# A change to a kernel

A Trainium2 kernel in raw Bass. Each change is traced through the code before it is run; then its result is given, and at the end why.

## The inputs

From the reference program:

~~~python
D_MODEL = 1024
BATCH = 1
SEQ = 512
DEPTH = 1
CHUNK = 64
EPS = 1e-6
ADA_PARTS = 6
M_HEADS = 4
M_HEAD_DIM = 256
M_WIDTH = M_HEADS * M_HEAD_DIM
CONV_WIDTH = 4
F_BIAS_LO = 3.0
F_BIAS_HI = 6.0
D_HEADS = 4
D_QK_DIM = 128
D_V_DIM = 2 * D_QK_DIM
D_QK_WIDTH = D_HEADS * 2 * D_QK_DIM
D_V_WIDTH = D_HEADS * D_V_DIM
Q_BLOCK = 128
IN_WIDTH = 2 * M_WIDTH + M_WIDTH + M_WIDTH + 2 * M_HEADS + 2 * D_QK_WIDTH + D_V_WIDTH + 2 * D_MODEL
P_HEADS = 8
N_KEYS = 128
N_EXPERTS = N_KEYS * N_KEYS
P_TOPK = 16
P_QUERY_DIM = 256
P_HALF = P_QUERY_DIM // 2
P_TOKEN_BLOCK = 128
kernel_name = "hybrid_mlstm_diffattn_peer_block"
_drawn_inputs = setup_inputs
def setup_inputs(seed: int = 0) -> dict:
    key = jax.random.key(seed)
    ks = jax.random.split(key, 26)
    f32 = jnp.float32
    def nrm(k, shape, scale):
        return jax.random.normal(k, shape, f32) * scale
    def gain(k, width):
        return 1.0 + nrm(k, (DEPTH, width), 0.05)
    f_bias = jnp.linspace(F_BIAS_LO, F_BIAS_HI, M_HEADS, dtype=f32)
    b_if = jnp.concatenate([nrm(ks[9], (DEPTH, M_HEADS), 0.1),
                            f_bias + nrm(ks[10], (DEPTH, M_HEADS), 0.1)], axis=-1)
    return {
        "x": nrm(ks[0], (BATCH, SEQ, D_MODEL), 1.0),
        "c": nrm(ks[1], (BATCH, D_MODEL), 1.0),
        "w_ada": nrm(ks[2], (DEPTH, D_MODEL, ADA_PARTS * D_MODEL), 0.5 * D_MODEL ** -0.5),
        "b_ada": nrm(ks[3], (DEPTH, ADA_PARTS * D_MODEL), 0.01),
        "g_pre_mix": gain(ks[4], D_MODEL),
        "g_post_mix": gain(ks[5], D_MODEL),
        "g_pre_ffn": gain(ks[6], D_MODEL),
        "g_post_ffn": gain(ks[7], D_MODEL),
        "w_in": nrm(ks[8], (DEPTH, D_MODEL, IN_WIDTH), D_MODEL ** -0.5),
        "b_if": b_if,
        "conv_w": nrm(ks[11], (DEPTH, CONV_WIDTH, 2 * M_WIDTH), CONV_WIDTH ** -0.5),
        "conv_b": nrm(ks[12], (DEPTH, 2 * M_WIDTH), 0.01),
        "m_head_gain": gain(ks[13], M_WIDTH),
        "lam_q1": nrm(ks[14], (DEPTH, D_QK_DIM), 0.1),
        "lam_k1": nrm(ks[15], (DEPTH, D_QK_DIM), 0.1),
        "lam_q2": nrm(ks[16], (DEPTH, D_QK_DIM), 0.1),
        "lam_k2": nrm(ks[17], (DEPTH, D_QK_DIM), 0.1),
        "d_head_gain": gain(ks[18], D_V_WIDTH),
        "w_br_m": nrm(ks[19], (DEPTH, M_WIDTH, D_MODEL), M_WIDTH ** -0.5),
        "w_br_d": nrm(ks[20], (DEPTH, D_V_WIDTH, D_MODEL), D_V_WIDTH ** -0.5),
        "w_out": nrm(ks[21], (DEPTH, D_MODEL, D_MODEL), D_MODEL ** -0.5),
        "w_query": nrm(ks[22], (DEPTH, D_MODEL, P_HEADS * P_QUERY_DIM), D_MODEL ** -0.5),
        "sub_keys": nrm(ks[23], (DEPTH, P_HEADS, 2, N_KEYS, P_HALF), P_HALF ** -0.5),
        "expert_u": nrm(ks[24], (DEPTH, N_EXPERTS, D_MODEL), D_MODEL ** -0.5),
        "expert_v": nrm(ks[25], (DEPTH, N_EXPERTS, D_MODEL), (P_HEADS * P_TOPK) ** -0.5),
    }
def setup_inputs(seed=0):
    import zlib
    import numpy as np
    out = dict(_drawn_inputs(seed))
    spreads = {}
    factors = {'g_post_ffn': 4.135, 'conv_b': 7.845}
    for name, (base, spread) in spreads.items():
        noise = np.random.default_rng([zlib.crc32(name.encode()), seed]).standard_normal(out[name].shape)
        drawn = base * np.exp(spread * noise) if base else spread * noise
        out[name] = jnp.asarray(drawn.astype(out[name].dtype))
    for name, factor in factors.items():
        out[name] = (out[name] * factor).astype(out[name].dtype)
    return out
~~~

## The kernel

This version passes the check below. Parts that the changes do not touch are left out, as marked.

~~~python
import math
from contextlib import ExitStack
import numpy as np
import concourse.bass as bass
from concourse import mybir
F32 = mybir.dt.float32
F32R = mybir.dt.float32r
U32 = mybir.dt.uint32
ALU = mybir.AluOpType
ACT = mybir.ActivationFunctionType
AX_X = mybir.AxisListType.X
P = 128
D = 1024
T = 512
KD = D // P
NT = T // P
EPS = 1e-6
HEADS = 4
DH = 256
# ... lines 20 to 22 left out
PH = 8
NK = 128
TOPK = 16
HALVES = 2
GC = 256
# ... lines 28 to 34 left out
def wait(eng, sem, value):
    if isinstance(value, int) and value <= 0:
        return
    eng.wait_ge(sem, value)
# ... lines 39 to 53 left out
class Alloc:
    sems = []
    def __init__(self, nc, tag):
        self.nc, self.tag, self.stack = nc, tag, ExitStack()
# ... lines 58 to 62 left out
    def sb(self, name, shape, dt=F32):
        return self.stack.enter_context(self.nc.sbuf_tensor(f"{self.tag}_{name}", shape, dt))
    def ps(self, name, shape, dt=F32):
        return self.stack.enter_context(self.nc.psum_tensor(f"{self.tag}_{name}", shape, dt))
    def sem(self, name):
        Alloc.sems.append(self.nc.alloc_semaphore(f"{self.tag}_{name}"))
        return Alloc.sems[-1]
    def block(self):
        return self.stack.enter_context(self.nc.Block())
def recycle_semaphores(nc, keep):
    nc.clear_and_free_semaphores([sem for sem in Alloc.sems if sem not in keep])
# ... lines 74 to 79 left out
def ada_columns(eng_sum, w_cols, silu_c, acc, step_done, count0, late=None):
    for k in range(KD):
        if late is not None and k == KD // 2:
            eng_sum.wait_ge(late, 16)
# ... lines 84 to 90 left out
def head_block(nc, con, slots, A, x_src, hi, lo):
# ... lines 92 to 94 left out
    with Alloc(nc, "head") as al:
# ... lines 96 to 101 left out
        acc = [al.sb(f"acc{i}", [P, GC]) for i in range(2)]
        row = [al.sb(f"row{i}", [1, GC]) for i in range(2)]
        x = al.sb("x", [P, NT, D])
        junk = al.sb("junk", [P, D])
# ... lines 106 to 111 left out
        rows_in, rows_b_in, consts, cols_ready, silu_ready = map(
            al.sem, ("rows_in", "rows_b_in", "consts", "cols_ready", "silu_ready"))
        a_turned, b_turned = al.sem("a_turned"), al.sem("b_turned")
        landed = [al.sem(f"landed{i}") for i in range(groups)]
        late = [al.sem(f"late{i}") for i in range(2)]
        x_in = [al.sem(f"x_in{i}") for i in range(NT)]
        acc_step, row_done, row_kept, summed_up, ada_done, scale_done, lam_in, lam_prod, lam_sum, lam_exp, lam_done = map(
            al.sem, ("acc_step", "row_done", "row_kept", "summed_up", "ada_done", "scale_done", "lam_in", "lam_prod", "lam_sum",
                     "lam_exp", "lam_done"))
        summed, meaned, powed, normed, act_normed, turned, modded, hi_done, lo_done, w_hi, w_lo = map(
            al.sem, ("summed", "meaned", "powed", "normed", "act_normed", "turned", "modded", "hi_done", "lo_done",
                     "w_hi", "w_lo"))
        block = al.block()
        def rows(eng, dst, r, src, n, sem):
            eng.dma_start(dst[r:r + n, :], src.rearrange("(r p) -> r p", p=P)).then_inc(sem, 16)
        @block.sync
        def _(sp):
# ... lines 129 to 146 left out
            for half, sems in enumerate(([landed[g] for g in PAIRS_OF[LAST]], late)):
                ks = slice(half * KD // 2, (half + 1) * KD // 2)
                for g, sem in zip(PAIRS_OF[LAST], sems):
                    sp.dma_start(raw[:, g, ks], w_ada_of(g)[:, ks]).then_inc(sem, 16)
# ... lines 151 to 169 left out
        def _(pe):
# ... lines 171 to 173 left out
            def dots(i):
# ... lines 175 to 177 left out
                for k in range(KD):
                    if g == PAIRS_OF[LAST][0] and k == KD // 2:
                        pe.wait_ge(late[0], 16)
# ... lines 181 to 240 left out
        def _(act):
            rows(act, rows_b, R_CONVW, A["conv_w"][0].rearrange("w c -> (w c)"), 64, rows_b_in)
            rows(act, rows_b, R_MGAIN, A["m_head_gain"][0], 8, rows_b_in)
            rows(act, rows_b, R_DGAIN, A["d_head_gain"][0], 8, rows_b_in)
# ... lines 245 to 257 left out
            for t in range(NT):
# ... lines 259 to 263 left out
                act.activation(junk[:], x[:, t], ACT.Square, accum_out=ss[:, t:t + 1]).then_inc(summed, 1)
# ... lines 265 to 289 left out
        def _(dve):
# ... lines 291 to 294 left out
            dve.tensor_scalar(ms[:], ss[:], 1.0 / D, EPS, ALU.mult, ALU.add).then_inc(meaned, 1)
# ... lines 296 to 306 left out
            def sums(p):
# ... lines 308 to 311 left out
                ada_columns(dve, raw[:, g], con.silu_c, acc[p % 2][:], acc_step, KD * (p - 1),
                            late[1] if p == LAST else None)
            def scales(p):
                dve.wait_ge(summed_up, p + 1)
                for at in (2 * p, KD + 2 * p):
                    dve.tensor_tensor(con.ada[:, at:at + 2], ps_ada[:, at:at + 2], con.cols_a[:, at:at + 2],
# ... lines 318 to 350 left out
class Slots:
    def __init__(self, al):
        self.whi = self.wlo = None
        self.raw = [al.sb(f"raw{i}", [P, KD, GC]) for i in range(2)]
        self.landed = [al.sem(f"landed{i}") for i in range(2)]
        self.loads = 0
    def rounded(self, al):
        self.whi, self.wlo = [[al.sb(f"{n}{i}", [P, KD, GC], F32R) for i in range(2)] for n in ("whi", "wlo")]
def project_block(nc, tag, slots, sections, make, ada=None, following=None, before=1, parts=False, begun=(), begun_k=0, closing=None,
                  between=None, third_here=False, third_next=False):
    with Alloc(nc, tag) as al:
# ... lines 362 to 366 left out
        part_hi, part_lo = al.sem("part_hi"), al.sem("part_lo")
        w_hi, w_lo, units = al.sem("w_hi"), al.sem("w_lo"), al.sem("units")
        freed = [al.sem(f"freed{i}") for i in range(4)]
        al.freed, al.banks = freed, bank
        empty_vector, empty_scalar = make(al)
        if ada:
            con, A, ada0, from_group, to_group = ada
            w_ada = A["w_ada"]
            ada_w, acc = al.sb("ada_w", [P, KD, GC]), [al.sb(f"ada_acc{i}", [P, GC]) for i in range(2)]
            ps_ada = al.ps("ps_ada", [P, 512])
            ada_in, acc_step, summed_up, ada_done = map(al.sem, ("ada_in", "acc_step", "summed_up", "ada_done"))
        plan, g0, u0 = [], 0, 0
        for kind, groups, load, operand in sections:
            per = {"T": 2, "N": 4}[kind]
            plan.append((kind, groups, load, operand, g0, u0, per))
# ... lines 382 to 430 left out
        def _(pe):
            def ada_sums(n, s):
                pe.wait_ge(acc_step, KD * (n + 1))
                for m in range(2):
                    mm = pe.matmul(ps_ada[:, bass.ds(2 * n + m, 1)],
                                   acc[s][:, m * P:(m + 1) * P], con.ones[:, 0:1], start=True, stop=True)
# ... lines 437 to 481 left out
        def view(eng):
            for sec, (kind, groups, load, operand, gb, ub, per) in enumerate(plan):
                for it in pairs(eng, groups // 2, True, sec == len(plan) - 1):
                    for s in range(2):
# ... lines 486 to 498 left out
                        if ada and from_group <= gb < to_group and eng is nc.vector:
# ... lines 500 to 502 left out
                            ada_columns(eng, ada_w, con.silu_c, acc[s][:], acc_step, KD * n)
# ... lines 504 to 544 left out
class Aside:
    GROUPS, UNITS = 4, 8
    def __init__(self, al, slots, load, hT, dst, bank):
        self.slots, self.load, self.hT, self.dst, self.bank = slots, load, hT, dst, bank
        self.base = 16 * slots.loads
        slots.loads += self.GROUPS // 2
        self.whi, self.wlo = slots.whi, slots.wlo
        self.hi_done, self.lo_done, self.unit_done, self.unit_kept = map(
            al.sem, ("aside_hi_done", "aside_lo_done", "unit_done", "unit_kept"))
# ... lines 554 to 584 left out
def mlstm_inputs_block(nc, con, slots, A, hT, qk, v, out_gate, gates, begun):
# ... lines 586 to 588 left out
    def load_gates(sp):
        sp.wait_ge(g["zeroed"], 1)
        for at, col in ROWS_OF:
            sp.dma_start(g["raw"][:, :, at:at + HEADS],
# ... lines 593 to 603 left out
    def make(al):
        acc = [al.sb(f"acc{i}", [P, T]) for i in range(2)]
        conv, silu_done = al.sem("conv"), al.sem("silu_done")
# ... lines 607 to 609 left out
        for n in ("zeroed", "landed", "cut", "done"):
            g[n] = al.sem(f"gate_{n}")
        def vector(dve, units_of, units):
# ... lines 613 to 616 left out
            for sec, it, s, c, u, bank, freed in units_of:
# ... lines 618 to 625 left out
                if sec == 0:
                    ch = 4 * it + 2 * s + c
                    wait(dve, silu_done, ch - 1)
                    dve.tensor_scalar(acc[c][:], bank[:], con.cols_b[:, bass.ds(R_CONVW + 48 + ch, 1)],
                                      con.cols_a[:, bass.ds(R_CONVB + ch, 1)], ALU.mult, ALU.add).then_inc(conv, 1)
                    for j in range(1, CONV):
                        dve.wait_ge(conv, 3 * ch + j)
                        op = dve.scalar_tensor_tensor(
                            out=acc[c][:, j:], in0=bank[:, 0:T - j],
                            scalar=con.cols_b[:, bass.ds(R_CONVW + 16 * (3 - j) + ch, 1)],
                            in1=acc[c][:, j:], op0=ALU.mult, op1=ALU.add)
# ... lines 637 to 640 left out
        def scalar(act, units_of, units):
            for sec, it, s, c, u, bank, freed in units_of:
                if sec == 0:
                    act.wait_ge(freed, it + 1)
                    act.activation(qk[:, bass.ds(4 * it + 2 * s + c, 1), :], acc[c][:].rearrange("p (a t) -> p a t", a=1),
# ... lines 646 to 656 left out
def mlstm_block(nc, con, slots, load, hT, sg, following, qk, v, out_gate, pre, y_hi, y_lo):
# ... lines 658 to 668 left out
    with Alloc(nc, "mlstm") as al:
# ... lines 670 to 677 left out
        cell, junk = al.sb("cell", [P, NT, DH]), al.sb("junk", [P, DH])
# ... lines 679 to 684 left out
        gb_kept = al.sem("gb_kept")
        ps_n = [al.ps(f"ps_n{i}", [P, T]) for i in range(NT)]
        (act_pre, dve_pre, ones_done, cols_t, col_done, floor_done, gb_done, ex_done, ee_done, mask_done, s_done,
         pt_done, pv_done, den_done, cell_done, ss_done, ms_done, pow_done, y_done, tr_done, tmp_done, hi_done,
         lo_done) = map(al.sem, (
# ... lines 690 to 697 left out
        def _(act):
# ... lines 699 to 713 left out
            for n in range(N + LATE):
# ... lines 715 to 719 left out
                for h in behind(n, 1):
                    for j in range(NT):
                        act.wait_ge(cell_done, NT * h + j + 1)
                        wait(act, ss_done, NT * h + j)
                        act.activation(junk[:], cell[:, j], ACT.Square, accum_out=ss[:, j:j + 1]).then_inc(ss_done, 1)
# ... lines 725 to 800 left out
        def _(dve):
# ... lines 802 to 833 left out
            def cells(h):
                dve.wait_ge(floor_done, 1)
                dve.wait_ge(pv_done, NT * (h + 1))
                for j in range(NT):
                    dve.tensor_tensor(pos[:, j:j + 1], ps_n[j][:, DH:DH + 1], floor[:, j, h:h + 1],
                                      ALU.max).then_inc(den_done, 1)
                dve.wait_ge(den_done, 9 * h + 4)
                for j in range(NT):
                    dve.scalar_tensor_tensor(out=den[:, j:j + 1], in0=ps_n[j][:, DH:DH + 1], scalar=-1.0,
                                             in1=pos[:, j:j + 1], op0=ALU.mult, op1=ALU.max).then_inc(den_done, 1)
                dve.wait_ge(den_done, 9 * h + 8)
                dve.reciprocal(rden[:], den[:]).then_inc(den_done, 1)
                dve.wait_ge(den_done, 9 * h + 9)
                wait(dve, y_done, NT * h)
                for j in range(NT):
                    dve.tensor_scalar(cell[:, j], ps_n[j][:, 0:DH], rden[:, j:j + 1], None,
                                      ALU.mult).then_inc(cell_done, 1)
            exponents(0)
            for n in range(N + LATE):
# ... lines 853 to 878 left out
                for h in behind(n, 0):
                    cells(h)
    return ps_s
def gated_branch_block(nc, tag, slots, load, y, sg, merged, following, begun, m_hl=None, ada=None, closing=None):
# ... lines 883 to 891 left out
    def make(al):
        prod = [al.sb(f"prod{i}", [P, T]) for i in range(2)]
        added, m_hi_done, m_lo_done, sig_done = map(al.sem, ("added", "m_hi_done", "m_lo_done", "sig_done"))
# ... lines 895 to 939 left out
def attention_block(nc, con, slots, load, hT, sg, following, qk, v, y_hi, y_lo):
# ... lines 941 to 950 left out
    with Alloc(nc, "attn") as al:
# ... lines 952 to 955 left out
        junk = al.sb("junk", [P, DH])
# ... lines 957 to 962 left out
        (s_done, masked, max_done, nb_done, p_done, rs_done, w_done, p1_done, a_done, at_done, awt_done, o_done,
         ss_done, ms_done, pow_done, y_done, tr_done, hi_done, lo_done) = map(al.sem, (
# ... lines 965 to 1021 left out
        def _(act):
            def norm(n):
# ... lines 1024 to 1032 left out
                act.activation(junk[:], ps_o[n % 2], ACT.Square, accum_out=ss[n % 2][:]).then_inc(ss_done, 1)
# ... lines 1034 to 1112 left out
def finish_block(nc, con, slots, A, m_hl, y, x, late_w, x_src, x1, kept_rows, hi, lo, begun):
# ... lines 1114 to 1117 left out
    w_hi_of, w_lo_of = [[own[0], own[1], late[0], late[1]] for own, late in zip((slots.whi, slots.wlo), late_w)]
    cols = lambda g: slice(g * GC, (g + 1) * GC)
    tokens = lambda t: slice(t * P, (t + 1) * P)
    with Alloc(nc, "fin") as al:
# ... lines 1122 to 1124 left out
        row_a, row_b = al.sb("row_a", [P, D]), al.sb("row_b", [P, D])
        h1 = al.sb("h1", [P, D])
# ... lines 1127 to 1130 left out
        h = [con.late[:, :, i * P:(i + 1) * P] for i in range(2)]
# ... lines 1132 to 1135 left out
        freed, x_in = [al.sem(f"freed{i}") for i in range(4)], [al.sem(f"x_in{i}") for i in range(NT)]
        (w_hi, w_lo, units, sq_done, diag_done, spread, row_done, sum_done, ms_done, pow_done, x1_done, ss2_done,
         turner_done, turned, modded, high_done, low_done, back, h0_kept, stored) = map(al.sem, (
# ... lines 1139 to 1141 left out
        cut_hi, cut_lo = al.sem("cut_hi"), al.sem("cut_lo")
        PIECES = [slice(k, k + 2) for k in range(0, KD, 2)]
# ... lines 1144 to 1146 left out
        def _(sp):
# ... lines 1148 to 1158 left out
            sp.dma_start(kept_rows[0], row_b[:]).then_inc(stored, 16)
            sp.wait_ge(h0_kept, 4)
            sp.dma_start(kept_rows[1], h1[:]).then_inc(stored, 16)
# ... lines 1162 to 1235 left out
        def _(act):
# ... lines 1237 to 1242 left out
            def keep_row(n):
                act.wait_ge(spread, n + 1)
                row = row_a if n < 2 else row_b
# ... lines 1246 to 1251 left out
            def square_tile(t):
                act.wait_ge(x1_done, t + 1)
                wait(act, ss2_done, t)
                junk = h1 if t < NT - 1 else row_a
                act.activation(junk[:], x[:, t], ACT.Square, accum_out=ss2[:, t:t + 1]).then_inc(ss2_done, 1)
# ... lines 1257 to 1268 left out
            for n, ks in enumerate(PIECES):
                act.activation(w_hi_of[1][:, ks], raw[1][:, ks],
                               ACT.Copy).then_inc(cut_hi if n < len(PIECES) - 1 else w_hi, 1)
# ... lines 1272 to 1293 left out
            for half in range(2):
                keep_h(h1, 1, half)
# ... lines 1296 to 1298 left out
        def _(dve):
# ... lines 1300 to 1315 left out
            def mean(kind, t):
# ... lines 1317 to 1323 left out
                dve.tensor_scalar(ms[kind][:, t:t + 1], src[:, t:t + 1], 1.0 / D, EPS, ALU.mult,
# ... lines 1325 to 1346 left out
            for n, ks in enumerate(PIECES):
                dve.wait_ge(*((cut_hi, n + 1) if n < len(PIECES) - 1 else (w_hi, 1)))
                dve.tensor_tensor(w_lo_of[1][:, ks], raw[1][:, ks], as_f32(w_hi_of[1][:, ks]),
                                  ALU.subtract).then_inc(cut_lo if n < len(PIECES) - 1 else w_lo, 1)
# ... lines 1351 to 1378 left out
class Consts:
    def __init__(self, al):
        self.ident, self.ones = al.sb("ident", [P, P]), al.sb("ones", [P, P])
        self.iota, self.pow_half = al.sb("iota", [P, P]), al.sb("pow_half", [P, 8])
        self.cols_a, self.cols_b = al.sb("cols_a", [P, NROWS_A]), al.sb("cols_b", [P, NROWS_B])
        self.silu_c, self.ada = al.sb("silu_c", [P, KD]), al.sb("ada", [P, 48])
        self.lam_cols, self.lam = al.sb("lam_cols", [P, 4]), al.sb("lam", [P, 1])
        self.gate_bias = al.sb("gate_bias", [HEADS, 2])
        self.scale_a, self.scale_b = al.sb("scale_a", [P, KD]), al.sb("scale_b", [P, KD])
        self.h0 = al.sb("h0", [P, D])
        self.sel = self.h0[0:HEADS, 0:HEADS * P].rearrange("q (h c) -> q h c", h=HEADS)
        self.late = al.sb("late", [P, KD, TD])
        self.gate_a, self.gate_b = al.sb("gate_a", [P, KD]), al.sb("gate_b", [P, KD])
def mixer(nc, con, slots, A, hT, x1, kept_rows, begun):
# ... lines 1393 to 1422 left out
    with Alloc(nc, "fin_y") as af:
        y, x_rows = af.sb("y", [P, NT, D]), af.sb("x", [P, NT, D])
        late_w = [[af.sb(f"late_{n}{i}", [P, KD, GC], F32R) for i in range(2)] for n in ("whi", "wlo")]
        af.sb("m", [P, 2 * KD, T])
        return finish_block(nc, con, slots, A, m_hl, y, x_rows, late_w, x, x1, kept_rows, *hT, begun_out)
U_RING, G_TOK = 4, 4
NG = 2
# ... lines 1430 to 1437 stand in the diff
        self.flat, self.taken = flat, 0
    def part(self, a, b, dt=F32):
        ap = self.flat[:, self.taken:self.taken + a * b]
        self.taken += a * b
        if dt != F32:
            ap = ap.bitcast(dt)
# ... lines 1444 to 1449 stand in the diff
        self.lists = [lists[:, 2 * t * HC * TOPK:2 * (t + 1) * HC * TOPK] for t in range(NT)]
        self.sc = [al.sb(f"sc{i}", [P, NT * HALVES, NK]) for i in range(2)]
        self.struck = al.sb("struck", [P, NT * HALVES, NK])
        self.kept, self.found, self.searched = map(al.sem, ("kept", "found", "searched"))
        self.top, self.ix = zip(*[self.views(x) for x in self.lists])
    @staticmethod
# ... lines 1456 to 1487 stand in the diff
def query_block(nc, con, slots, ring, A, hT, begun):
    with Alloc(nc, "query") as al:
        raw, landed, base = slots.raw, slots.landed, 16 * slots.loads
# ... lines 1491 to 1498 stand in the diff
        freed = [al.sem(f"freed{i}") for i in range(4)]
        keys_in, w_hi, w_lo, units, turned, keys_kept, scored = map(al.sem, (
            "keys_in", "w_hi", "w_lo", "units", "turned", "keys_kept", "scored"))
# ... lines 1502 to 1504 left out
        def _(sp):
            for i in range(2):
                half = A["sub_keys"][0][i * PH // 2:(i + 1) * PH // 2]
                sp.dma_start(keys[i][:], half.rearrange("h c n d -> n (h c) d")).then_inc(keys_in, 16)
            for g in range(2, PH):
                wait(sp, w_lo, g - 2)
                sp.dma_start(raw[g % 2][:], load(sp, g // 2, g % 2)).then_inc(landed[g % 2], 16)
            for m in range(U_RING):
                sp.wait_ge(w_lo, PH - 2 + m // 2)
                ring.load_u(sp, A, m)
        @block.gpsimd
        def _(pool):
            for g in range(1, PH):
# ... lines 1518 to 1520 left out
        def _(pe):
# ... lines 1522 to 1536 left out
            def scores(h):
                for c in range(HALVES):
                    pe.wait_ge(freed[(2 * h + c) % 4], h // 2 + 1)
                for q in range(2):
                    wait(pe, rt.kept, 2 * (h - 2) + q + 1)
# ... lines 1542 to 1548 left out
            for q in range(4):
                for m in range(4):
                    mm = pe.transpose(ps[q][:, m, :], keys[q // 2][:, 4 * (q % 2) + m, :], con.ident[:])
                mm.then_inc(turned, 1)
            for g in range(1, PH):
# ... lines 1554 to 1557 left out
            scores(PH - 1)
        @block.scalar
        def _(act):
            def keep_scores(h):
                for q in range(2):
                    act.wait_ge(scored, 2 * h + q + 1)
                    wait(act, rt.searched, h - 1)
                    act.activation(rt.sc[h % 2][:, 4 * q:4 * q + 4, :], ps[2 * (h % 2) + q][:],
                                   ACT.Copy).then_inc(rt.kept, 1)
            for g in range(PH):
                if g + 1 < PH:
# ... lines 1569 to 1577 left out
            keep_scores(PH - 1)
        @block.vector
        def _(dve):
# ... lines 1581 to 1583 left out
            for h in range(PH - LATE_HEADS):
                for piece in range(PIECES):
                    rt.search(dve, h, piece)
    return rt
class Ring:
    def __init__(self, al, slots):
        self.tile = [slots.raw[i // 2][:, (i % 2) * KD // 2:(i % 2 + 1) * KD // 2, :].rearrange("p k n -> p (k n)")
                     for i in range(U_RING)]
        self.u_in, self.v_in = [[al.sem(f"{n}{i}") for i in range(U_RING)] for n in ("u_in", "v_in")]
    def load_u(self, sp, A, n):
        s = n % U_RING
        sp.dma_start(self.tile[s], A["expert_u"][n * P:(n + 1) * P, :]).then_inc(self.u_in[s], 16)
    def load_v(self, sp, A, n):
# ... lines 1597 to 1609 stand in the diff
        g, c = r // SLOTS, r % SLOTS
# ... lines 1611 to 1622 stand in the diff
        g, c, k = r // SLOTS, r % SLOTS, r % KEPT
        act.wait_ge(self.dot_done, r + 1)
        act.activation(self.raw[:, k:k + 1], self.dots[:, k:k + 1], ACT.Gelu).then_inc(self.raw_done, 1)
        act.wait_ge(self.raw_done, r + 1)
        act.activation(self.coef[:, k:k + 1], self.raw[:, k:k + 1], ACT.Copy,
# ... lines 1628 to 1634 stand in the diff
        else:
            dve.wait_ge(self.acc_done, r)
            dve.scalar_tensor_tensor(out=acc, in0=v, scalar=self.coef[:, k:k + 1], in1=acc,
                                     op0=ALU.mult, op1=ALU.add).then_inc(self.acc_done, 1)
PAIR_BLOCKS = (0, 0, 1, 16), (16, 1, 4, 8), (40, 4, 8, 4), (56, 8, 16, 1)
# ... lines 1640 to 1647 stand in the diff
    at = [[] for n in range(NEXP)]
    for s in range(R_STEPS):
        at[FIRST_ROUTE + s * 2 // 3].append((0, s))
    for j in range(2 * R_STEPS):
        at[FIRST_SLOT - 1 + j * 3 // 2].append((1 + j // R_STEPS, j % R_STEPS))
    return at
def slots_of_steps():
    at, r = [[] for n in range(NEXP)], 0
    for n in range(FIRST_SLOT, NEXP):
        if n >= S0 or (n - FIRST_SLOT) % 3 != 2:
            at[n].append(r)
            r += 1
    return at
ROUTE_AT, IN_AT = route_steps(), slots_of_steps()
AFTER = IN_AT[-1][-1] + 1
class RouteSpace:
    def __init__(self, wide, main, rest):
        self.pick = wide.part(SLOTS, TOPK)
        self.cand, self.cand2 = main.part(PH, PAIRS), main.part(PH, PAIRS)
        self.ixf = main.part(HC, TOPK)
        self.best, self.bpos = main.part(PH, TOPK), main.part(PH, TOPK, U32)
        self.eg, self.ge = main.part(PH, TOPK), main.part(PH, TOPK)
        self.rank = [main.part(PH, TOPK) for c in range(HALVES)]
        self.shifted = [rest.part(PH, TOPK, U32) for i in range(3)]
        self.gsum, self.ginv = rest.part(1, PH)[:, 0, :], rest.part(1, PH)[:, 0, :]
def experts(nc, con, ring, rt, A, x1, kept_rows, lists1, dst):
    with Alloc(nc, "xp") as al:
        big = al.sb("w", [P, NK * TD])
        w = big[:].rearrange("p (n t) -> p n t", t=TD)
        cells = lambda a, b: big[:, a * TD:b * TD]
# ... lines 1678 to 1692 stand in the diff
        key = [[(rest if o == 3 else early).part(PH, TOPK) for c in range(HALVES)] for o in range(NT)]
        chunk = lambda ap: ap.rearrange("p (h k) -> p h k", h=PH)
        gate = [chunk(got.gate[0]), early.part(PH, TOPK), early.part(PH, TOPK), chunk(got.gate[1])]
        top, ix = [[views[t] for t in (0, 2, 3)] for views in (rt.top, rt.ix)]
        top.append(again_top)
        ix.append(again_ix)
# ... lines 1699 to 1702 left out
        ps_g = [b[:].rearrange("p (k n) -> p k n", n=NK) for b in bank[4:6]]
        distance, ps_s = [b[:].rearrange("p (k n) -> p k n", n=NK) for b in bank[6:8]]
        out = [[bank[4 + 2 * t + h] for h in range(2)] for t in range(ND)]
        (u_done, gelu_done, chosen, exp_done, sub_done, keys_done, ranked, is_rank, picked, sum_inv, slots_t, slots_done,
         away, measured, hot_j_done, hot_i_done, g_done, g_kept, g_in_place, w_in_place) = map(al.sem, (
# ... lines 1708 to 1710 left out
        (v_used, closed, again_in, h1_in, row_b_in, x_in, ss_done, summed, chain_done, pow_done, yg_done, dve_sum, stored,
         ss0_done, ms0_done, pow0_done, y0_done, sum0_done) = map(al.sem, (
             "v_used", "closed", "again_in", "h1_in", "row_b_in", "x_in", "ss_done", "summed", "chain_done", "pow_done",
             "yg_done", "dve_sum", "stored", "ss0_done", "ms0_done", "pow0_done", "y0_done", "sum0_done"))
        STAGES, RANKS = 10, 9
        group_of = lambda n: n - S0 if S0 <= n < S0 + N_HOT else None
# ... lines 1717 to 1727 stand in the diff
                ring.load_u(sp, A, n)
            for n in range(NEXP):
                if n < U_RING:
                    sp.wait_ge(u_done, NEXP - 3 + n)
                else:
                    sp.wait_ge(v_used, n - 3)
# ... lines 1734 to 1745 stand in the diff
                    rows, half = slice((NG + t) * P, (NG + t + 1) * P), slice(h * 512, (h + 1) * 512)
                    sp.wait_ge(dve_sum, 2 * t + h + 1)
                    sp.dma_start(dst[rows, half], x[:, NG + t, half]).then_inc(stored, 16)
# ... lines 1749 to 1752 left out
        def _(pe):
            def products(n):
# ... lines 1755 to 1757 left out
                for k in range(KD):
                    mm = pe.matmul(ps_u[n % 4][:, 0:TD], u_of[n % U_RING][:, k, :], con.late[:, k, :], start=(k == 0),
# ... lines 1760 to 1784 left out
            for n in range(NEXP):
# ... lines 1786 to 1793 left out
                if n < NEXP - 1:
                    mm.then_inc(v_used, 1)
        @block.scalar
        def _(act):
# ... lines 1798 to 1816 left out
            def keep_gates(q, n):
# ... lines 1818 to 1820 left out
                act.activation(w[:, n:NK, G_TOK * q:G_TOK * (q + 1)], ps_g[q % 2].rearrange("p k n -> p n k")[:, n:NK, :],
                               ACT.Copy).then_inc(g_kept, 1)
            def exponents(o):
                act.wait_ge(sub_done, o + 1)
# ... lines 1825 to 1831 stand in the diff
                q = group_of(n + 1)
                if q is not None:
                    distances(q)
                for r in IN_AT[n - 1] if n else []:
                    got.weigh(act, r)
# ... lines 1837 to 1844 left out
            for r in range(AFTER - 1, 2 * SLOTS):
                got.weigh(act, r)
                if r == AFTER + 3:
# ... lines 1848 to 1854 stand in the diff
                    for m in range(2 * ND):
                        act.wait_ge(closed, m + 1)
                        act.wait_ge(ss0_done, 1)
                        wait(act, ss_done, m)
                        act.activation(junk[:, 0:512], out[m // 2][m % 2][:], ACT.Square,
# ... lines 1860 to 1862 left out
        @block.gpsimd
        def _(pool):
            def power0(g):
# ... lines 1866 to 1873 stand in the diff
                pool.tensor_tensor(rstd[:, t:t + 1], ms[:, t:t + 1], con.pow_half[:, 0:1], ALU.pow).then_inc(pow_done, 1)
            power0(1)
        @block.vector
        def _(dve):
            def at(o, k):
                dve.wait_ge(chosen, STAGES * o + k)
            def top8(out8, src, o, k):
                for h in range(PH):
                    op = dve.max(out=out8(h), in_=src(h))
                op.then_inc(chosen, 1)
                at(o, k)
            def where(out8, vals, src, o, k):
                for h in range(PH):
                    op = dve.max_index(out=out8(h), in_max=vals(h), in_values=src(h))
                op.then_inc(chosen, 1)
                at(o, k)
            def strike(out64, vals, src, o, k):
                for h in range(PH):
                    op = dve.match_replace(out=out64(h), in_to_replace=vals(h), in_values=src(h), imm_value=NEG)
                op.then_inc(chosen, 1)
                at(o, k)
            def route(o, s):
                at8 = lambda ap, half: lambda h: ap[:, h, 8 * half:8 * half + 8]
                e = spaces[o]
# ... lines 1898 to 1905 stand in the diff
                        dve.wait_ge(g_done, N_HOT)
                        dve.wait_ge(measured, N_HOT)
                    dve.tensor_copy(e.ixf, ix[o]).then_inc(chosen, 1)
                    t4 = top[o].rearrange("p (h c) k -> p h c k", c=2)
                    for at0, a0, a1, b1 in PAIR_BLOCKS:
                        shape = [P, PH, a1 - a0, b1]
# ... lines 1912 to 1916 left out
                    at(o, 2)
# ... lines 1918 to 1922 left out
                elif s == 3:
                    top8(at8(e.best, 1), c2_of, o, 6)
                    wait(dve, exp_done, o)
                    dve.tensor_tensor(e.eg, e.best, e.best[:, :, 0:1].to_broadcast([P, PH, TOPK]),
# ... lines 1927 to 1929 left out
                elif s == 5:
# ... lines 1931 to 1935 left out
                    if o == 3:
                        dve.wait_ge(v_used, 3)
                    dve.tensor_tensor(gate[o], e.ge, e.ginv.unsqueeze(2).to_broadcast([P, PH, TOPK]),
                                      ALU.mult).then_inc(chosen, 1)
                else:
                    c, s = (s - 6) // 3, (s - 6) % 3
                    p4 = e.pick.rearrange("p (h k) a -> p h k a", h=PH)
                    if s == 0:
                        at(o, 10)
                        wait(dve, keys_done, 2 * o + c)
                        opts = con.iota[:, 0:TOPK].unsqueeze(1).to_broadcast([P, SLOTS, TOPK])
                        mine = e.rank[c].rearrange("p h k -> p (h k)").unsqueeze(2).to_broadcast([P, SLOTS, TOPK])
                        dve.tensor_tensor(e.pick, mine, opts, ALU.is_equal).then_inc(is_rank, 1)
                    elif s == 1:
                        dve.wait_ge(is_rank, HALVES * o + c + 1)
                        nums = e.ixf.rearrange("p (h c) k -> p h c k", c=2)[:, :, c, :].unsqueeze(2).to_broadcast(
                            [P, PH, TOPK, TOPK])
                        dve.tensor_tensor(p4, p4, nums, ALU.mult).then_inc(picked, 1)
                    else:
                        dve.wait_ge(picked, HALVES * o + c + 1)
                        dve.tensor_reduce(key[o][c].rearrange("p h k -> p (h k)"), e.pick, AX_X, ALU.add).then_inc(keys_done, 1)
                        if c == 1 and o in (0, 3):
                            dve.wait_ge(keys_done, 2 * o + 2)
                            dve.scalar_tensor_tensor(out=chunk(got.idx[o // 3]), in0=key[o][0], scalar=float(NK),
                                                     in1=key[o][1], op0=ALU.mult, op1=ALU.add).then_inc(got.idx_done, 1)
            def pair_ranks(o, before):
# ... lines 1962 to 1989 left out
                at(o, before)
# ... lines 1991 to 2015 left out
            rows_of = lambda r: con.h0[:] if r < SLOTS else h1
            def slot_work(r):
                if r == SLOTS:
# ... lines 2019 to 2025 stand in the diff
                dve.wait_ge(ss0_done, g + 1)
                dve.tensor_scalar(ms0[:, g:g + 1], ss0[:, g:g + 1], 1.0 / D, EPS, ALU.mult, ALU.add).then_inc(ms0_done, 1)
            def scale0(g):
                dve.wait_ge(pow0_done, g + 1)
                dve.wait_ge(row_b_in, 16)
                dve.wait_ge(got.acc_done, SLOTS * (g + 1))
                dve.scalar_tensor_tensor(out=got.acc[g], in0=got.acc[g], scalar=rstd0[:, g:g + 1], in1=row_b,
                                         op0=ALU.mult, op1=ALU.mult).then_inc(y0_done, 1)
            def sum0(g):
                dve.wait_ge(x_in, 16 * NT)
                dve.wait_ge(y0_done, g + 1)
                dve.tensor_tensor(x[:, g], x[:, g], got.acc[g], ALU.add).then_inc(sum0_done, 1)
            def mean(t):
# ... lines 2039 to 2042 left out
                dve.tensor_scalar(ms[:, t:t + 1], ssum[:, t:t + 1], 1.0 / D, EPS, ALU.mult, ALU.add).then_inc(chain_done, 1)
            def with_gain(m):
                t, h = m // 2, m % 2
                dve.wait_ge(ss_done, m + 1)
                dve.tensor_tensor(yg[:, m, :], out[t][h][:], row_b[:, h * 512:(h + 1) * 512],
                                  ALU.mult).then_inc(yg_done, 1)
            def add_half(m):
                t, half = m // 2, slice(m % 2 * 512, (m % 2 + 1) * 512)
                dve.wait_ge(pow_done, t + 1)
                dve.wait_ge(yg_done, m + 1)
# ... lines 2053 to 2060 stand in the diff
                    copy_slots(1)
                    copy_slots(2)
                if group_of(n + 1) is not None:
                    weighted_rows(group_of(n + 1))
# ... lines 2065 to 2071 left out
            for r in range(AFTER, 2 * SLOTS):
                slot_work(r)
                if r - AFTER < R_STEPS:
# ... lines 2075 to 2083 stand in the diff
                        with_gain(2 * t)
                        mean(t)
                        with_gain(2 * t + 1)
            got.add(dve, 2 * SLOTS - 1)
# ... lines 2088 to 2092 left out
def build_program(nc, A, out):
    Alloc.sems = []
    x1 = nc.dram_tensor("x1_scratch", (T, D), F32, kind="Internal").ap()
    kept_rows = nc.dram_tensor("rows_scratch", (2, P, D), F32, kind="Internal").ap()
    lists1 = nc.dram_tensor("lists_scratch", (P, 2 * HC * TOPK), F32, kind="Internal").ap()
    with Alloc(nc, "con") as al:
        con, slots = Consts(al), Slots(al)
        with Alloc(nc, "weights") as aw:
# ... lines 2101 to 2105 left out
            rt = query_block(nc, con, slots, ring, A, hT, begun)
        experts(nc, con, ring, rt, A, x1, kept_rows, lists1, out.rearrange("b s d -> (b s) d"))
# ... lines 2108 to 2110 left out
def kernel(**inputs):
# ... lines 2112 to 2115 left out
    for name in NAMES:
        a = np.asarray(inputs[name])
        if name == "expert_u":
            a = a.reshape(NK, NK, KD, P).transpose(0, 3, 2, 1).reshape(NK * P, KD * NK)
# ... lines 2120 to 2124 left out
    rows = np.concatenate([np.asarray(inputs[name])[0] for name in ("expert_u", "expert_v")], axis=1)
    arrays["in_expert_rows"] = rows
    views["expert_rows"] = nc.dram_tensor("in_expert_rows", rows.shape, mybir.dt.from_np(rows.dtype),
# ... lines 2128 to 2132 left out
~~~

## The check

Each version is built for the chip and then run in the instruction-level simulator with its race detector on. The run must end, and the outputs must be finite and agree with the reference within bounds. A version can fail by a data race, a semaphore race, a deadlock, NaN or inf, wrong values, a read of memory that it has not written, or a refusal by the build. The simulator fills memory that was never written with NaN and refuses most reads of bytes that still belong to an earlier tile.

## Change 1, to the kernel above

~~~diff
--- before.py
+++ after.py
@@ -1430,8 +1430,12 @@
 ND = NT - NG
 T0, TD = NG * P, ND * P
 SLOTS = PH * TOPK
-ROWS = 4
+ROWS, MORE, EXTRA = 4, 124, 2
 KEPT = 8
+def buffer_of(r):
+    return r % ROWS if r < MORE else (r - MORE + ROWS) % (ROWS + EXTRA)
+def lands_as(r):
+    return 16 * len([q for q in range(r + 1) if buffer_of(q) == buffer_of(r)])
 NEXP = NK
 class Pieces:
     def __init__(self, flat):
@@ -1444,6 +1448,9 @@
         return ap.rearrange("p (a b) -> p a b", b=b)
 HC = PH * HALVES
 PIECES, LATE_HEADS = 4, 2
+ALL, FIRST, OTHERS = range(NT * HALVES), range(HALVES), range(HALVES, NT * HALVES)
+SEARCHES = ([(h, ALL) for h in range(PH - LATE_HEADS)] + [(h, FIRST) for h in range(PH - LATE_HEADS, PH)] +
+            [(h, OTHERS) for h in range(PH - LATE_HEADS, PH)])
 class Routing:
     def __init__(self, al):
         lists = al.sb("lists", [P, 2 * NT * HC * TOPK])
@@ -1456,32 +1463,33 @@
     def views(flat):
         both = Pieces(flat)
         return both.part(HC, TOPK), both.part(HC, TOPK, U32)
-    def search(self, dve, h, piece):
+    def search(self, dve, n, piece):
+        h, xs = SEARCHES[n]
         sc, struck, lo8, hi8 = self.sc[h % 2], self.struck, slice(0, 8), slice(8, 16)
         each = [(x, self.top[x // HALVES][:, HALVES * h + x % HALVES, :], self.ix[x // HALVES][:, HALVES * h + x % HALVES, :])
-                for x in range(NT * HALVES)]
+                for x in xs]
         if piece == 0:
             dve.wait_ge(self.kept, 2 * h + 2)
             for x, top, ix in each:
                 op = dve.max(out=top[:, lo8], in_=sc[:, x, :])
             op.then_inc(self.found, 1)
         elif piece == 1:
-            dve.wait_ge(self.found, 4 * h + 1)
+            dve.wait_ge(self.found, 4 * n + 1)
             for x, top, ix in each:
                 op = dve.max_index(out=ix[:, lo8], in_max=top[:, lo8], in_values=sc[:, x, :])
             op.then_inc(self.found, 1)
         elif piece == 2:
-            dve.wait_ge(self.found, 4 * h + 2)
+            dve.wait_ge(self.found, 4 * n + 2)
             for x, top, ix in each:
                 op = dve.match_replace(out=struck[:, x, :], in_to_replace=top[:, lo8], in_values=sc[:, x, :],
                                        imm_value=NEG)
             op.then_inc(self.found, 1)
         else:
-            dve.wait_ge(self.found, 4 * h + 3)
+            dve.wait_ge(self.found, 4 * n + 3)
             for x, top, ix in each:
                 op = dve.max(out=top[:, hi8], in_=struck[:, x, :])
             op.then_inc(self.found, 1)
-            dve.wait_ge(self.found, 4 * h + 4)
+            dve.wait_ge(self.found, 4 * n + 4)
             for x, top, ix in each:
                 op = dve.max_index(out=ix[:, hi8], in_max=top[:, hi8], in_values=struck[:, x, :])
             op.then_inc(self.searched, 1)
@@ -1491,8 +1499,9 @@
         slots.loads += PH // 2
         whi, wlo = slots.whi, slots.wlo
         keys_t, qry = al.sb("keys_t", [P, HC, NK]), al.sb("qry", [P, HC, T])
-        keys = [al.sb(f"keys{i}", [P, HC // 2, NK]) for i in range(2)]
+        keys = [al.sb("keys0", [P, HC // 2, NK])]
         rt = Routing(al)
+        keys.append(al.sb("keys1", [P, HC // 2, NK]))
         begun_home = [al.ps(f"begun{i}", [P, T]) for i in range(2)]
         bank = begun + [al.ps(f"bank{i}", [P, T]) for i in range(2)]
         ps = [al.ps(f"ps{i}", [P, 4, NK]) for i in range(4)]
@@ -1597,13 +1606,14 @@
         s = n % U_RING
         sp.dma_start(self.tile[s], A["expert_v"][0][n * P:(n + 1) * P, :]).then_inc(self.v_in[s], 16)
 class Gathered:
-    def __init__(self, al, late):
-        self.rows = al.sb("rows", [P, ROWS, 2 * D])
+    def __init__(self, al, late, more):
+        rows = al.sb("rows", [P, ROWS, 2 * D])
+        self.rows = [rows[:, i, :] for i in range(ROWS)] + more
         acc, idx, gate = al.sb("acc", [P, D]), al.sb("idx", [P, SLOTS], U32), al.sb("gate", [P, SLOTS])
         late_acc, late_idx, late_gate = late
         self.acc, self.idx, self.gate = [acc[:], late_acc], [idx[:], late_idx], [gate[:], late_gate]
         self.dots, self.raw, self.coef = [al.sb(n, [P, KEPT]) for n in ("dots", "raw", "coef")]
-        self.row_in = [al.sem(f"row_in{i}") for i in range(ROWS)]
+        self.row_in = [al.sem(f"row_in{i}") for i in range(ROWS + EXTRA)]
         self.idx_done, self.dot_done, self.raw_done, self.coef_done, self.acc_done = map(
             al.sem, ("idx_done", "dot_done", "raw_done", "coef_done", "acc_done"))
     def fetch(self, pool, r, table):
@@ -1611,12 +1621,12 @@
         if c == 0:
             pool.wait_ge(self.idx_done, g + 1)
         at = bass.IndirectOffsetOnAxis(ap=self.idx[g][:, c:c + 1], axis=0)
-        wait(pool, self.acc_done, r - ROWS + 1)
-        pool.indirect_dma_start(out=self.rows[:, r % ROWS, :], out_offset=None, in_=table,
-                                in_offset=at).then_inc(self.row_in[r % ROWS], 16)
+        wait(pool, self.acc_done, r - (ROWS if r < MORE else ROWS + EXTRA) + 1)
+        pool.indirect_dma_start(out=self.rows[buffer_of(r)], out_offset=None, in_=table,
+                                in_offset=at).then_inc(self.row_in[buffer_of(r)], 16)
     def dot(self, dve, r, h_rows):
-        u, k = self.rows[:, r % ROWS, 0:D], r % KEPT
-        dve.wait_ge(self.row_in[r % ROWS], 16 * (r // ROWS + 1))
+        u, k = self.rows[buffer_of(r)][:, 0:D], r % KEPT
+        dve.wait_ge(self.row_in[buffer_of(r)], lands_as(r))
         dve.scalar_tensor_tensor(out=u, in0=u, scalar=1.0, in1=h_rows, op0=ALU.mult, op1=ALU.mult,
                                  accum_out=self.dots[:, k:k + 1]).then_inc(self.dot_done, 1)
     def weigh(self, act, r):
@@ -1628,7 +1638,7 @@
                        scale=self.gate[g][:, c:c + 1]).then_inc(self.coef_done, 1)
     def add(self, dve, r):
         g, c, k = r // SLOTS, r % SLOTS, r % KEPT
-        acc, v = self.acc[g], self.rows[:, r % ROWS, D:2 * D]
+        acc, v = self.acc[g], self.rows[buffer_of(r)][:, D:2 * D]
         dve.wait_ge(self.coef_done, r + 1)
         if c == 0:
             dve.tensor_scalar(acc, v, self.coef[:, k:k + 1], None, ALU.mult).then_inc(self.acc_done, 1)
@@ -1640,8 +1650,9 @@
 PAIRS = 64
 ROUTED = 0, 2, 3, 1
 R_STEPS = 12
-FIRST_ROUTE = LATE_HEADS * PIECES
-FIRST_SLOT = FIRST_ROUTE + R_STEPS * 2 // 3 + 2
+FIRST_ROUTE = LATE_HEADS
+REST = FIRST_ROUTE + R_STEPS * 2 // 3
+FIRST_SLOT = REST + 2
 S0 = FIRST_SLOT + 2 * R_STEPS * 3 // 2
 N_HOT = TD // G_TOK
 def route_steps():
@@ -1678,15 +1689,16 @@
         again = cells(0, 2)
         again_top, again_ix = Routing.views(again)
         late_idx, late_gate = cells(2, 3)[:, 0:SLOTS].bitcast(U32), cells(2, 3)[:, SLOTS:2 * SLOTS]
-        h1, acc1, row_b, junk = cells(4, 8), cells(8, 12), cells(12, 16), cells(16, 20)
-        x = cells(20, 36).rearrange("p (t d) -> p t d", d=D)
-        yg = cells(36, 44).rearrange("p (m d) -> p m d", d=512)
-        got = Gathered(al, (acc1, late_idx, late_gate))
+        more = [cells(4, 12), cells(12, 20)]
+        h1, acc1, row_b, junk = cells(20, 24), cells(24, 28), cells(28, 32), cells(32, 36)
+        x = cells(36, 52).rearrange("p (t d) -> p t d", d=D)
+        yg = cells(52, 60).rearrange("p (m d) -> p m d", d=512)
+        got = Gathered(al, (acc1, late_idx, late_gate), more)
         hot_all, slot_all = al.sb("hot", [P, 4 * G_TOK * NK]), al.sb("slot", [P, 3 * TD])
         hot = [hot_all[:, i * G_TOK * NK:(i + 1) * G_TOK * NK].rearrange("p (k n) -> p k n", n=NK) for i in range(4)]
         hot_j, hot_i = hot[0:2], hot[2:4]
         slot = [slot_all[:, i * TD:(i + 1) * TD] for i in range(3)]
-        early = Pieces(cells(80, 112))
+        early = Pieces(cells(80, 108))
         spaces = [RouteSpace(early, early, early)] * 3
         rest = Pieces(slot_all[:])
         spaces.append(RouteSpace(Pieces(con.late[:].rearrange("p k t -> p (k t)")), Pieces(hot_all[:]), rest))
@@ -1717,11 +1729,11 @@
         gated = lambda n: G_TOK * min(max(n + 1 - S0, 0), N_HOT)
         placed = lambda n: max(n + 1 - S0, 0)
         u_of = [tile.rearrange("p (k n) -> p k n", k=KD) for tile in ring.tile]
-        FIRST_END, DENSE_END = SLOTS + 2, 2 * SLOTS - 12
+        FIRST_END, DENSE_END = SLOTS + 44, 2 * SLOTS - 8
         block = al.block()
         @block.sync
         def _(sp):
-            sp.wait_ge(rt.searched, PH)
+            sp.wait_ge(rt.searched, len(SEARCHES))
             sp.dma_start(lists1, rt.lists[1]).then_inc(away, 16)
             for n in range(U_RING, NEXP):
                 sp.wait_ge(u_done, n - 3)
@@ -1734,12 +1746,12 @@
                 ring.load_v(sp, A, n)
                 if n == 5:
                     sp.dma_start(again, lists1).then_inc(again_in, 16)
-                if n == 11:
+                if n == 27:
                     sp.dma_start(h1, kept_rows[1]).then_inc(h1_in, 16)
-                if n == 19:
+                if n == 35:
                     sp.dma_start(row_b, kept_rows[0]).then_inc(row_b_in, 16)
-                if n >= 27 and n % 4 == 3 and n < 27 + 4 * NT:
-                    t = (n - 27) // 4
+                if n >= 43 and n % 4 == 3 and n < 43 + 4 * NT:
+                    t = (n - 43) // 4
                     sp.dma_start(x[:, t], x1[t * P:(t + 1) * P, :]).then_inc(x_in, 16)
             for t in range(ND):
                 for h in range(2):
@@ -1825,7 +1837,7 @@
                 act.activation(spaces[o].ge, spaces[o].eg, ACT.Exp).then_inc(exp_done, 1)
             def square(g):
                 act.wait_ge(got.acc_done, SLOTS * (g + 1))
-                act.wait_ge(v_used, 20)
+                act.wait_ge(v_used, 36)
                 wait(act, ss0_done, g)
                 act.activation(junk, got.acc[g], ACT.Square, accum_out=ss0[:, g:g + 1]).then_inc(ss0_done, 1)
             for n in range(NEXP):
@@ -1848,7 +1860,7 @@
                     exponents(3)
                 if r == FIRST_END:
                     square(0)
-                if r == FIRST_END + 8:
+                if r == FIRST_END + 11:
                     act.wait_ge(sum0_done, 1)
                     act.dma_start(dst[0:P, :], x[:, 0]).then_inc(stored, 16)
                 if r == DENSE_END:
@@ -1866,8 +1878,10 @@
                 pool.wait_ge(ms0_done, g + 1)
                 pool.tensor_tensor(rstd0[:, g:g + 1], ms0[:, g:g + 1], con.pow_half[:, 0:1], ALU.pow).then_inc(pow0_done, 1)
             for r in range(2 * SLOTS):
+                if r == MORE:
+                    pool.wait_ge(v_used, 20)
                 got.fetch(pool, r, A["expert_rows"])
-                if r == FIRST_END + ROWS:
+                if r == FIRST_END + 8:
                     power0(0)
             for t in range(ND):
                 pool.wait_ge(chain_done, t + 1)
@@ -1898,8 +1912,8 @@
                 c_of, c2_of = (lambda h: e.cand[:, h, :]), (lambda h: e.cand2[:, h, :])
                 if s == 0:
                     wait(dve, keys_done, 2 * o)
-                    if o == 0:
-                        dve.wait_ge(rt.searched, PH)
+                    if o < 3:
+                        dve.wait_ge(rt.searched, PH if o == 0 else len(SEARCHES))
                     if o == 3:
                         dve.wait_ge(again_in, 16)
                         dve.wait_ge(u_done, NEXP)
@@ -2019,7 +2033,7 @@
                     dve.wait_ge(h1_in, 16)
                 got.dot(dve, r, rows_of(r))
                 if r == SLOTS + 1:
-                    dve.wait_ge(v_used, 12)
+                    dve.wait_ge(v_used, 28)
                 if r > 0:
                     got.add(dve, r - 1)
             def mean0(g):
@@ -2053,8 +2067,9 @@
                 dve.scalar_tensor_tensor(out=x[:, NG + t, half], in0=yg[:, m, :], scalar=rstd[:, t:t + 1],
                                          in1=x[:, NG + t, half], op0=ALU.mult, op1=ALU.add).then_inc(dve_sum, 1)
             for n in range(NEXP):
-                if n < FIRST_ROUTE:
-                    rt.search(dve, PH - LATE_HEADS + n // PIECES, n % PIECES)
+                if n < FIRST_ROUTE or REST <= n < REST + LATE_HEADS:
+                    for piece in range(PIECES):
+                        rt.search(dve, PH - LATE_HEADS + (n if n < FIRST_ROUTE else n - REST + LATE_HEADS), piece)
                 for o, s in ROUTE_AT[n]:
                     route(o, s)
                 if n == S0 - 1:
@@ -2075,9 +2090,9 @@
                     route(3, r - AFTER)
                 if r == FIRST_END + 2:
                     mean0(0)
-                if r == FIRST_END + 5:
+                if r == FIRST_END + 8:
                     scale0(0)
-                if r == FIRST_END + 6:
+                if r == FIRST_END + 9:
                     sum0(0)
                 if r == DENSE_END + 2:
                     for t in range(ND):
~~~

### Trace

1. Hunks in order.
 - Constants: MORE=124, EXTRA=2, `buffer_of`, `lands_as`.
 - `SEARCHES`, and `search` by index n with `found` counted 4n.
 - keys1 is allocated after `Routing`, so rt moves 4 KiB down.
 - `Gathered`: six row buffers, two of them cells of w, and six `row_in` semaphores.
 - FIRST_ROUTE 8→2, REST=10, FIRST_SLOT=12, S0=48.
 - Cells: more 4..20, h1 20..24, acc1 24..28, row_b 28..32, junk 32..36, x 36..52, yg 52..60; early 80..108.
 - FIRST_END=172, DENSE_END=248; SP's `searched` wait, DMA steps 27, 35 and 43, `v_used` 36, pool's `v_used` 20, power0 at FIRST_END+8, route waits, `v_used` 28, late searches in DVE steps 0, 1, 10, 11, scale0 and sum0 at +8 and +9.

2. Row ring. r=0..123 use r%4. r=124→4, 125→5, 126→0, 127→1, 128→2, 129→3, 130→4. Is a buffer refilled too soon? fetch(126) waits `acc_done` 121, so add(120), the last user of buffer 0, is complete. fetch(127) waits 122 for row 121. fetch(130) waits 125 for row 124. fetch(123), still under the old rule, waits 120 for row 119. The last, 255, waits 250 for row 249, and both 249 and 255 fall on (r-120)%6=3. The dot that overwrites u precedes the add on the same FIFO engine.

3. Landing counts. Buffer 0 holds rows 0, 4, ..., 120, which is 31 landings; row 126 is the 32nd, so its wait is 512. Buffer 4's first is row 124, wait 16. One fetch per semaphore is in flight, since the next waits for the add. The Trainium skill's DMA page says only the full 16 means landed and asks for one semaphore per in-flight slot; `self.row_in[buffer_of(r)]` with `lands_as(r)` does that.

4. Buffers inside w. `cells(4, 12)` is 8*256=2048 floats, equal to 2*D. Does PE still read them? Pool does `wait_ge(v_used, 20)` before fetch(124). In the unchanged code again (cells 0..2) loads at n=5 behind `v_used` 2, so v_used k covers cells below k. Cells 4..20 are consumed, and dots 124 and 125 read only after landing.

5. Other moved cells. h1 at n=27 has v_used 24; acc1 is written first by add(128), after DVE's wait 28; row_b at n=35 has 32; junk waits 36; x tiles at n=43, 47, 51, 55 have 40, 44, 48, 52, exactly the ends of their four-cell pieces. yg 52..60 is written behind `ss_done`, itself behind `closed`, when PE is in its last step. No two of these ranges meet.

6. early: 28*256=7168 floats. Parts: 2048 pick, 1024 cand, 256 ixf, 256 best/bpos, 256 eg/ge, 256 rank, 384 shifted, 16 sums, 768 keys, 256 gates = 5520. It fits.

7. rt lives in freed memory under the expert block. It now starts 4 KiB, four cells, lower, and early's end falls by the same four (112→108). If lists began at 112 before, they are now 108..116, sc 116..124, struck 124..128, inside w rather than under the rows buffer after it. Unseen allocations fix the base, but the shift and the new bound agree. This matters: late searches at steps 10 and 11 now overlap fetches allowed once `idx_done` rises at step 9. `keep_gates` writes `w[:, n:NK` only from about S0=48, after those searches.

8. Searches. n=6: head 6, x 0..1; 7: head 7, x 0..1; 8 and 9: x 2..7. Each search adds 4 to `found` and 1 to `searched`, so waits 4n+1..4n+4 match. sc[0] holds head 6 and sc[1] head 7, and nothing refills them. Route 0 reads token tile 0 only, so `searched` 8 is enough; o=1 and 2 wait 10. Step 11 runs search 9 before route(1,0) (FIRST_SLOT-1=11), so DVE does not wait on its own later work.

9. Steps. Route 0 spans 2..9. Routes 1 and 2 run 11+j*3//2, last at 11+34=45, before copy_slots at 47. Slots: steps 12..47 give 24, 48..127 give 80, AFTER=104, below MORE. Route 3 covers r=104..115, so its second index list exists before fetch(128). Pool's v_used 20 wait at r=124 holds no weight needed by PE's second pass: route 3 follows the u pass, and `v_used` follows PE and the v loads.

10. SP now waits `searched` 10 before load_u(4). Previously all eight searches preceded any route. Now DVE reaches search 9 only at step 11, after route 0. Can route 0 need u tile 4? Route 0 has s=3 and s=4 at step 4, and its normalisation must use ACT's `exponents(0)`. Tiles 0..3 are loaded already, so u_done can reach 4. If ACT calls exponents(0) after a wait for u product 4, there is a cycle: ACT, load_u(4), searched 10, DVE route 0, exp_done. If it calls it earlier in step 4, the chain closes. ACT's loop lines holding that call are left out (1837 to 1844), so this stays open and cannot be claimed.

11. Tail. ACT squares acc0 after weigh(172): acc_done 128 and v_used 36 both arrive independently. DVE mean0 at 174 follows add(173), whose weigh follows square(0). Pool's power0 comes after fetch(180), which waits acc_done 175; DVE reaches that at slot_work(175), past mean0. DVE scale0 at 180 needs fetch(180), issued before power0, then pow0_done. sum0 at 181 needs x_in 64, from v step 55. ACT stores after weigh(183), whose dot follows sum0. No ring forms.

12. DENSE_END=248: ACT's four squares wait on `closed` and ss0_done 1. DVE's block at 250 waits ss_done, and ACT got there through weigh(248), already fed. Pool's fetch(255) needs add(249), in slot_work(250), before that block. Power for the dense tiles comes after all fetches, and the printed block at 250 does not wait for pow_done.

13. Weighing. No printed line gives a race, a stale read, a wrong count or an illegal operand. The riskiest new access is the gather into cells 4..20, closed by `pool.wait_ge(v_used, 20)`. The remaining doubt is the possible hang in step 10, whose deciding lines are unseen. A pass is forecast, with deadlock as the alternative.

Verdict before the run: it passes the check (chance of passing: 64 in 100).

### Result

The version passed the check.

## Why change 1 passed

A near version read memory that it had not written, or went out of bounds:

~~~text
RuntimeError: Attempt to read data for sbuf tensor query_struck (id: 147) accessed memory that's potentially conflicting with
  - xp_rows (line 64, 
~~~

From that version to this one:

~~~diff
--- before.py
+++ after.py
@@ -1500,6 +1500,7 @@
         whi, wlo = slots.whi, slots.wlo
         keys_t, qry = al.sb("keys_t", [P, HC, NK]), al.sb("qry", [P, HC, T])
-        keys = [al.sb(f"keys{i}", [P, HC // 2, NK]) for i in range(2)]
+        keys = [al.sb("keys0", [P, HC // 2, NK])]
         rt = Routing(al)
+        keys.append(al.sb("keys1", [P, HC // 2, NK]))
         begun_home = [al.ps(f"begun{i}", [P, T]) for i in range(2)]
         bank = begun + [al.ps(f"bank{i}", [P, T]) for i in range(2)]
@@ -1698,5 +1699,5 @@
         hot_j, hot_i = hot[0:2], hot[2:4]
         slot = [slot_all[:, i * TD:(i + 1) * TD] for i in range(3)]
-        early = Pieces(cells(80, 112))
+        early = Pieces(cells(80, 108))
         spaces = [RouteSpace(early, early, early)] * 3
         rest = Pieces(slot_all[:])
~~~

The fragile place is the query block's leftover buffers lying under the expert block's. Step 11 now runs the last late search, after route 0 has ended at step 9 and raised `idx_done`, so Pool may already gather into `rows` while `struck` is in use.

`keys1` holds 8·128 floats per partition, 4 KiB, or four cells of w (TD=256 floats). With both key tiles ahead of `Routing`, lists, sc and struck (8+8+4=20 cells) likely took cells 112..132. Then struck occupied the 4 KiB past w's 128 cells, where xp_rows begins. The near run fits: a read of `query_struck` conflicted with `xp_rows`.

`keys.append(al.sb("keys1", ...))` after `rt = Routing(al)` pulls the group down to 108..128, inside w, and `early = Pieces(cells(80, 108))` gives those four cells up; route space needs 5520 of the 7168 floats. keys1 then lies beyond, but its transposes were over in the query block.

The deciding rule comes from the message: the simulator refuses most reads of bytes now owned by another tile. In the old kernel every search ended by step 7, before route 0 began, so no gather could precede the last read of struck.

On a chip. No chip run of this version is shown, and a pass in the simulator leaves that open.

The trace in hindsight. The forecast was right. Step 7 decided it: it saw the four-cell shift, the matching bound of 108, and the overlap of steps 10 and 11 with fetches allowed from step 9. It left the base as "If lists began at 112 before", a guess on left-out allocations that the near run's message supports. Step 13 then named the gather into cells 4..20 as riskiest, not struck against rows. Step 10 left a possible hang over `exponents(0)` open on left-out lines; the pass settles that no such hang occurs in the simulator.

To carry over. When a change delays the last use of an earlier block's buffers past the first write of a later block's, add up both layouts in bytes and check that every buffer still in use lies clear of the bytes that the new tiles write before its last use, including what follows the large one.
